# A change to a kernel

A Trainium2 kernel in raw Bass. Each change is traced through the code before it is run; then its result is given, and at the end why.

## The inputs

From the reference program:

~~~python
D_MODEL = 1024
BATCH = 1
SEQ = 256
DEPTH = 2
GRID_W = 64
CTX_LEN = 256
N_MIXERS = 2
N_A_LAYERS = (DEPTH + 1) // 2
N_B_LAYERS = DEPTH // 2
D_FF = 2816
N_MOD = 9
EPS = 1e-6
ROPE_BASE = 10000.0
Q_BLOCK = 128
NEG_INF = -1e30
A_HEADS = 8
A_HEAD_DIM = 64
A_V_DIM = 2 * A_HEAD_DIM
A_QKV_COLS = 3 * A_HEADS * A_V_DIM
A_WIDTH = A_HEADS * A_V_DIM
B_Q_HEADS = 16
B_KV_HEADS = 4
B_HEAD_DIM = 64
B_GROUP = B_Q_HEADS // B_KV_HEADS
B_QKV_COLS = (B_Q_HEADS + 2 * B_KV_HEADS) * B_HEAD_DIM
B_WIDTH = B_Q_HEADS * B_HEAD_DIM
WINDOW = 128
BAND_BLOCK = 128
DEPTH_2 = 1
N_HEADS_DIL = 6
N_HEADS_MOBA = 6
N_HEADS_MEM = 4
N_HEADS_MIX = N_HEADS_DIL + N_HEADS_MOBA + N_HEADS_MEM
HEAD_DIM = D_MODEL // N_HEADS_MIX
W_DIL = N_HEADS_DIL * HEAD_DIM
W_MOBA = N_HEADS_MOBA * HEAD_DIM
W_MEM = N_HEADS_MEM * HEAD_DIM
MIX_WIDTH = W_DIL + W_MOBA + W_MEM
IN_WIDTH = 3 * W_DIL + 3 * W_MOBA + W_MEM
DIL_CONFIGS = ((128, 1), (512, 4), (2048, 16))
MOBA_BLOCK = 256
MOBA_TOPK = 3
def setup_inputs(seed=0):
    out = dict(first_inputs(seed))
    for name, value in second_inputs(seed + 1).items():
        if name != "x":
            out[name + "_2"] = value
    return out
def setup_inputs(seed=0):
    import zlib
    import numpy as np
    out = dict(_drawn_inputs(seed))
    spreads = {}
    factors = {'a_q_gain': 2.822,
     'a_k_gain': 2.705,
     'b_q_gain': 7.103,
     'b_k_gain': 7.031,
     'b_sink': 8.0,
     'qg_dil_2': 5.651,
     'kg_dil_2': 5.344,
     'qg_moba_2': 5.583,
     'kg_moba_2': 5.316,
     'qg_mem_2': 4.609,
     'kg_mem_2': 4.853,
     'g_memtok_2': 3.481,
     'og_dil_2': 15.614,
     'og_moba_2': 15.169,
     'og_mem_2': 20.372,
     'g_ffn_2': 11.875}
    for name, (base, spread) in spreads.items():
        noise = np.random.default_rng([zlib.crc32(name.encode()), seed]).standard_normal(out[name].shape)
        drawn = base * np.exp(spread * noise) if base else spread * noise
        out[name] = jnp.asarray(drawn.astype(out[name].dtype))
    for name, factor in factors.items():
        out[name] = (out[name] * factor).astype(out[name].dtype)
    return out
~~~

## The kernel

This version passes the check below. Parts that the changes do not touch are left out, as marked.

~~~python
from contextlib import ExitStack
import concourse.bass as bass
# ... lines 3 to 8 stand in the diff
AX_X = mybir.AxisListType.X
P = 128
D = 1024
KC = D // P
NT = 256
HALVES = 2
FC = 22
WO_T = 3
R = 4
AHEAD = 3
HEAD = 64
# ... lines 20 to 27 left out
ADA_PART = (14, 14, 8)
# ... lines 29 to 31 left out
BATCH = {host: START_BATCHES + n for n, (host, _) in enumerate(ADA_HOST)}
SIDE_AT = {"wi0": 0, "wi1": 1}
BATCH_MAX = 11
C_AT = 2 * (BATCH_MAX - 1)
EXPERT_CHUNKS = 128
TOPK = 16
PEER_ROWS = 16
TOKENS_PER_GROUP = 4
# ... lines 40 to 45 stand in the diff
SMALL = {}
_at = 0
for _name, _n in (("a_q", 1), ("a_k", 1), ("a_sub", 1), ("b_q", 1), ("b_k", 1), ("dil_q", 1), ("dil_k", 1),
                  ("moba_q", 1), ("moba_k", 1), ("mem_q", 1), ("mem_k", 1), ("g_mix", KC), ("g_mem", KC),
                  ("og", KC), ("g_ffn", KC), ("one", 1), ("pick", 2 * KC - 1), ("sink", 16), ("lam", 4 * HEAD), ("c", 2 * KC),
                  ("ada_b", 2 * ADA_CHUNKS)):
    SMALL[_name] = (_at, _n)
    _at += _n
N_SMALL = _at
def stream_plan():
    at, first = 0, {}
    for name, n in (("ada0", ADA_TILES * ADA_PART[0]), ("wi0", 2 * FC), ("wo0", KC * WO_T), ("qkv_a", 24),
# ... lines 58 to 62 left out
        first[name] = at
        at += n
    return first, at
# ... lines 66 to 75 left out
def ring_plan():
    at, first = 0, {}
    for name, n in (("wi0", 2 * FC), ("wo0", KC * WO_T), ("qkv_a", 24),
# ... lines 79 to 84 left out
        first[name] = at
        at += n
    return first, at
RING, N_RING = ring_plan()
ADA_AT = [(RING[pair], RING[pair] + ADA_TILES * len(HOSTED[pair])) for pair in ("pair_a", "pair_b")]
# ... lines 90 to 93 left out
def ada_source(g):
    part = 0 if g < ADA_PART[0] else 1 if g < ADA_PART[0] + ADA_PART[1] else 2
    return FIRST[f"ada{part}"] + ADA_TILES * (g - sum(ADA_PART[:part]))
def program(nc, w_stream, x_in, mem_in, small_in, const_in, rope_in, fan_in, mask_in, bias_in, sub_in, gelu_dram, out):
    with ExitStack() as ctx:
        def sb(name, shape, at, dt=F32):
            return nc.alloc_sbuf_tensor_at(name, shape, dt, offset=at)
        def sem(name):
            return ctx.enter_context(nc.semaphore(name))
        KB = 1024
# ... lines 104 to 157 left out
        strip_sum = sb("strip_sum", [P, C_AT + 2], scratch + 22 * KB + 2016)
        cs = sb("cs", [P, KC, C_AT + STRIP], scratch + 25 * KB + 448)
        mem = sb("mem", [P, KC, NT], scratch + 27 * KB + 128)
        dens = sb("dens", [P, KC, 4, 2], scratch + 35 * KB + 128)
        o_sums = sb("o_sums", [P, KC, 4], scratch + 35 * KB + 384)
        o_root = sb("o_root", [P, KC, 4], scratch + 35 * KB + 512)
        G = sb("G", [P, P, NT], gates_at)
# ... lines 165 to 172 stand in the diff
        pw_hi = sb("pw_hi", [P, 2, NT], peer_at + 4 * KB, F32R)
        pw_lo = sb("pw_lo", [P, 2, NT], peer_at + 6 * KB, F32R)
        zeros = sb("zeros", [P, 512], peer_at + 12 * KB)
        ident_kept = sb("ident_kept", [P, P], peer_at + 14 * KB)
        sums_tok = sb("sums_tok", [P, 2, D], base)
        bank = [ctx.enter_context(nc.psum_tensor(f"bank{n}", [P, 512], F32)) for n in range(8)]
        in_loaded = sem("in_loaded")
# ... lines 180 to 226 left out
        def of(stage, name):
            key = f"{stage}_{name}"
            if key not in stage_sems:
                stage_sems[key] = sem(key)
            return stage_sems[key]
# ... lines 232 to 244 left out
        def modulated(layer, shift, scale):
            return (lambda c, half: mod_col(layer, scale, c, half)), (lambda c, half: mod_col(layer, shift, c, half))
# ... lines 247 to 251 left out
        for name, halves, groups, src, (scale, shift), summed in (
# ... lines 253 to 262 left out
            NORMS[name] = dict(halves=halves, groups=groups, src=src, scale=scale, shift=shift, summed=summed,
# ... lines 264 to 279 left out
        def piece_count(u, m, half=None):
            at = sum(len(pieces(n)) for n in range(u))
            return at + 1 + max(k for k, (row, hv) in enumerate(pieces(u)) if row == m and half in (None, hv, *hv))
# ... lines 283 to 298 left out
        def next_splits(stage, u, m):
            per = WO_T if stage[:2] == "wo" else 1
            tiles = [RING[stage] + per * m + k + AHEAD for k in range(per)]
# ... lines 302 to 374 left out
        def wi_steps(engine, f, step, unrolled=False):
# ... lines 376 to 480 left out
        def _(act):
            chain = [0]
            def link(ins):
                chain[0] += 1
                ins.then_inc(act_chain, 1)
                act.wait_ge(act_chain, chain[0])
            def split(t, i=0, per=0):
                if isinstance(i, int):
                    t, per = t + per * i, 0
                    if t >= N_RING or is_ada(t):
                        return
                s = t % R
                act.wait_ge(raw_loaded[s], 16 * (t // R + 1) + 16 * (per // R) * i)
                if t >= R or per:
                    act.wait_ge(tile_used, t - R + 1 + per * i)
                nc.scalar.activation(w_hi[:, s, :], raw[:, s, :], ACT.Copy).then_inc(hi_ready, 1)
            def batch_out(host):
# ... lines 498 to 501 left out
                nc.scalar.activation(batch_rows(host), STRIPS[host][:, :], ACT.Copy).then_inc(rows_ready, 1)
            def start_out(b):
                act.wait_ge(ada_done, b + 1)
                nc.scalar.activation(start_rows[:, b, :], bank[4 + b][:, :], ACT.Copy).then_inc(rows_ready, 1)
            def root_table():
                link(nc.scalar.activation(tiny[:, 9:10], tiny[:, 0:1], ACT.Sqrt))
            def norm_by_halves(name, split_next, between):
# ... lines 509 to 515 left out
                def high(step):
                    half, c = step // KC, step % KC
                    act.wait_ge(z_ready, n["chunk_at"] + step + 1)
                    nc.scalar.activation(H[:, half, 0, c, :], z_buf(c)[:, half_cols("LC"[half])], ACT.Identity,
                                         bias=n["shift"](c, half), scale=n["scale"](c, half)).then_inc(hh_ready, 1)
                rows = list(range(KC - late(u), KC))
# ... lines 522 to 535 left out
            def norm(name, before={}):
# ... lines 537 to 563 left out
                else:
                    at = 0
                    for g, (chunks, size) in enumerate(n["groups"]):
                        for c in chunks:
# ... lines 568 to 570 left out
                            nc.scalar.activation(cols(stage_sq[:, at % 2, :], hv), n["src"](c), ACT.Square,
                                                 scale=size ** -0.5).then_inc(sq_ready, 1)
# ... lines 573 to 584 left out
            def squares(update, m, halves):
# ... lines 586 to 590 left out
                nc.scalar.activation(to.rearrange("p (a n) -> p a n", a=2) if halves == "LC" else to, src, ACT.Square,
                                     scale=D ** -0.5).then_inc(x_sq_ready, 1)
# ... lines 593 to 628 left out
            def project(stage):
# ... lines 630 to 640 left out
                for k, t in enumerate(tiles):
# ... lines 642 to 652 left out
                    if t["kind"] == "n":
# ... lines 654 to 656 left out
                        nc.scalar.activation(stage_sq[:, y % 2, 0:w], proj_bank(k)[:, 0:w], ACT.Square,
                                             scale=HEAD ** -0.5).then_inc(of(stage, "sq_ready"), 1)
# ... lines 659 to 661 left out
            def attend_a():
# ... lines 663 to 690 left out
                def root(n, heads):
                    act.wait_ge(of("pair_a", "var_ready"), n + 1)
                    part = o_root[:, heads[0]:heads[-1] + 1, :]
                    nc.scalar.activation(part, part, ACT.Sqrt).then_inc(of("pair_a", "root_ready"), 1)
                def high(c):
                    act.wait_ge(of("pair_a", "o_turned"), c + 1)
                    nc.scalar.activation(h_ap(0, c, "LC"), cols(head_bank(c), "LC"), ACT.Identity, bias=tiny[:, 1:2],
                                         scale=sm("a_sub")).then_inc(of("pair_a", "oh_ready"), 1)
                last = len(units_a)
                splits = after_ada("pair_a")
                for u in range(last + LAG + 1):
# ... lines 702 to 711 left out
                    if u == last + 1:
                        split(splits[1])
                        split(splits[2])
                    p = values_due(u, 0)
                    if p is not None:
# ... lines 717 to 722 left out
            def attend(pair):
                plan = PAIRS[pair]
                units, per = plan["units"], plan["per"]
                def exps(u):
# ... lines 727 to 732 left out
                    for c in range(2):
                        ins = nc.scalar.activation(probs[:, u % 3, c, 0:n], logits[:, u % 2, c, 0:n], ACT.Exp,
                                                   bias=tiny[:, 16 + 2 * (u % 2) + c:17 + 2 * (u % 2) + c], scale=1.0,
# ... lines 736 to 740 left out
                def copies(u):
# ... lines 742 to 747 left out
                    for c in range(2):
                        to = pT[:, p % 2, c * D:c * D + nk * NT].rearrange("p (k q) -> p k q", k=nk)[
                            :, :, q * P:(q + 1) * P]
                        ins = nc.scalar.activation(to, bank[4 + c][:, 0:hi].rearrange("p (k q) -> p k q", q=P),
                                                   ACT.Copy)
                    ins.then_inc(of(pair, "pT_ready"), 1)
                def o_out(p):
                    act.wait_ge(of(pair, "pv_ready"), p + 1)
                    if pair == "pair_b":
                        nc.scalar.activation(H[:, 0, 0, p, :], value_bank(pair, p)[:, 0:NT], ACT.Copy
                                             ).then_inc(of(pair, "o_ready"), 1)
                    else:
                        nc.scalar.activation(Qc[:, p, :], value_bank(pair, p)[:, 0:NT], ACT.Copy
# ... lines 761 to 770 left out
                for t in after_ada(pair):
                    split(t)
            def project_out(stage, halves, update):
# ... lines 774 to 779 left out
                for m in range(KC):
                    for t in next_splits(stage, update, m)[0]:
                        split(t)
# ... lines 783 to 792 left out
            for c in range(KC):
                nc.scalar.activation(cols(x_squares[:, c, :], "LC"), X[:, :, c, :], ACT.Square, scale=D ** -0.5
                                     ).then_inc(x_squared, 1)
            def first_half():
                start_out(0)
                for n in range(AHEAD):
                    split(RING["wi0"] + n)
# ... lines 800 to 827 left out
            nc.scalar.activation(H[:, 1, 0, :, :], mem[:, :, :], ACT.Copy).then_inc(mem_split, 1)
# ... lines 829 to 841 left out
            t0 = RING["peer"]
            t1, t2 = t0 + EARLY_CHUNKS, t0 + 2 * EARLY_CHUNKS
            def gelu_table():
                link(nc.scalar.activation(tiny_gelu, zeros[:, 0:1], ACT.Gelu))
            tiny_gelu = gelu_in[:, 0, 0:1]
            gelu_table()
            def early(i, q, first=False, at=0):
                split(t0 + at + q + AHEAD, i, R)
                act.wait_ge(tile_used, t0 + at + q + 1 + R * i)
                if not first:
# ... lines 852 to 855 left out
                act.dma_start(gelu_dram[bass.ds(c, 1)].rearrange("o p n -> p (o n)"), gelu[:, q, :]
# ... lines 857 to 859 left out
            with act.Fori(1, EXP_CHUNKS // R) as i:
# ... lines 861 to 864 left out
            gelu_table()
            with act.Fori(0, (ROUTE_CHUNKS - EXP_CHUNKS) // R) as i:
                for q in range(R):
                    early(i, q, at=EXP_CHUNKS)
            for n in range(3):
                act.wait_ge(of("peer", "idx_tr"), n + 1)
                nc.scalar.activation(idx_T[:, n, :], bank[n][:, 0:NT], ACT.Copy).then_inc(of("peer", "idx_ready"), 1)
# ... lines 872 to 879 stand in the diff
                if not (first and q == 0):
                    gates_out(k - 1, (q - 1) % R, TOKENS_PER_GROUP * (k - 1))
            for q in range(R):
                spread_step(0, q, True)
            with act.Fori(1, SPREAD_GROUPS // R) as i:
                for q in range(R):
                    spread_step(i, q)
            gates_out(SPREAD_GROUPS - 1, R - 1, TOKENS_PER_GROUP * (SPREAD_GROUPS - 1))
            def load_gelu(i, q):
                act.dma_start(gelu_in[:, q, :], gelu_dram[bass.ds(R * i + q, 1)].rearrange("o p n -> p (o n)")
# ... lines 890 to 894 left out
            def hi_of(c, b):
                act.wait_ge(of("peer", "w_ready"), c + 1)
                nc.scalar.activation(pw_hi[:, b, :], pw[:, b, :], ACT.Copy).then_inc(of("peer", "w_hi"), 1)
            hi_of(0, 0)
            def early_v(i, q, last):
# ... lines 900 to 902 left out
                split(t1 + q + AHEAD, i, R)
                if not last:
                    load_gelu(i + 1, q)
            with act.Fori(0, EARLY_CHUNKS // R - 1) as i:
# ... lines 907 to 913 left out
            for b in range(2):
                split(t2 + b + AHEAD)
# ... lines 916 to 918 left out
            def two_chunks(i):
                for b in range(2):
                    t = t2 + 2 + 2 * b
                    c = EARLY_CHUNKS + 2 * i + 2 + b
                    split(t + AHEAD, i, 4)
                    act.wait_ge(tile_used, t + 1 + 4 * i)
                    gelu_of(c, b)
                    split(t + 1 + AHEAD, i, 4)
                    act.wait_ge(tile_used, t + 2 + 4 * i)
                    hi_of(c, b)
            with act.Fori(0, (EXPERT_CHUNKS - EARLY_CHUNKS) // 2 - 2) as i:
# ... lines 930 to 932 left out
            for dh in range(2):
                nc.scalar.activation(sums_tok[:, 0, dh * 512:(dh + 1) * 512], bank[dh][:, :], ACT.Copy
                                     ).then_inc(of("peer", "act_tok"), 1)
        @block.vector
        def _(dve):
            chain = [0]
            def link(ins):
                chain[0] += 1
                ins.then_inc(dve_chain, 1)
                dve.wait_ge(dve_chain, chain[0])
            def split(t, i=0, per=0):
                if isinstance(i, int):
                    t, per = t + per * i, 0
                    if t >= N_RING or is_ada(t):
                        return
                s = t % R
                dve.wait_ge(hi_ready, split_at(t) + 1 + per * i)
                nc.vector.tensor_tensor(w_lo[:, s, :], raw[:, s, :], w_hi[:, s, :].bitcast(F32), ALU.subtract
                                        ).then_inc(lo_ready, 1)
            def batch_store(host):
# ... lines 953 to 957 left out
                nc.vector.tensor_tensor(to, src, added[:, :, :, None].to_broadcast([P, n, 4, 2]), ALU.add
                                        ).then_inc(mod_stored, 1)
            def start_store(b):
# ... lines 961 to 963 left out
                for n in range(2):
                    g = ADA_ORDER[2 * b + n]
                    ins = nc.vector.tensor_tensor(to[:, g, :, :], src[:, n, :, :],
                                                  added[:, g, :][:, :, None].to_broadcast([P, 4, 2]), ALU.add)
                ins.then_inc(mod_stored, 1)
            def norm(name, after={}):
# ... lines 970 to 972 left out
                def low(c):
                    dve.wait_ge(hh_ready, n["chunk_at"] + c + 1)
                    y = z_buf(c)
                    if n["shift"] is not None:
                        dve.wait_ge(y_ready, n["shifted_at"] + c + 1)
                        y = stage_y[:, c % 2, :]
                    nc.vector.tensor_tensor(h_ap(1, c, hv), cols(y, hv), h_ap(0, c, hv).bitcast(F32), ALU.subtract
                                            ).then_inc(hl_ready, 1)
                for g, (chunks, _) in enumerate(n["groups"]):
                    rs = stage_rs[:, g % 2, :]
                    dve.wait_ge(rs_ready, n["group_at"] + g + 1)
                    link(nc.vector.reciprocal(rs[:, 0:w], rs[:, 0:w]))
                    for c in chunks:
                        if c >= 4:
                            dve.wait_ge(hl_ready, n["chunk_at"] + c - 3)
                        if n["shift"] is None:
                            ins = nc.vector.scalar_tensor_tensor(out=cols(z_buf(c), hv), in0=n["src"](c),
                                                                 scalar=n["scale"](c, 0), in1=cols(rs, hv),
                                                                 op0=ALU.mult, op1=ALU.mult)
                        else:
                            ins = nc.vector.tensor_tensor(cols(z_buf(c), hv), n["src"](c), cols(rs, hv), ALU.mult)
# ... lines 994 to 1000 left out
            def norm_by_halves(name, split_next, rest_of_update):
                n = NORMS[name]
                def turn_rs(half):
                    dve.wait_ge(rs_ready, n["group_at"] + half + 1)
                    link(nc.vector.reciprocal(stage_rs[:, half, 0:NT], stage_rs[:, half, 0:NT]))
                def z(step):
# ... lines 1007 to 1009 left out
                    nc.vector.tensor_tensor(z_buf(c)[:, half_cols("LC"[half])], X[:, half, c, :], stage_rs[:, half, 0:NT],
                                            ALU.mult).then_inc(z_ready, 1)
                def low(step):
# ... lines 1013 to 1015 left out
                    nc.vector.tensor_tensor(H[:, half, 1, c, :], stage_y[:, c % 2, half_cols("LC"[half])],
                                            H[:, half, 0, c, :].bitcast(F32), ALU.subtract).then_inc(hl_ready, 1)
                turn_rs(0)
                z(0)
                for t in split_next[:-1]:
                    split(t)
                z(1)
                low(0)
                split(split_next[-1])
# ... lines 1025 to 1046 left out
            def late_rows(stage, u, half, gate, per):
                for m in range(KC - late(u), KC):
                    if half == "L":
                        dve.wait_ge(half_done, late_count(u, m))
                    else:
                        dve.wait_ge(tile_used, RING[stage] + per * (m + 1))
                    update(m, "LC".index(half), late_bank(u, m, half)[:, half_cols(half)],
                           gate(m, "LC".index(half))).then_inc(x_done, 1)
            def rows_out(stage, u, gate, per):
                halves, n = UPDATES[u]
                for m in range(KC):
# ... lines 1058 to 1061 left out
                    if m < KC - n:
                        dve.wait_ge(tile_used, RING[stage] + per * (m + 1))
# ... lines 1064 to 1068 left out
            def ffn(f, layer, which, halves, up):
                w = width(halves)
                t0, t1 = RING[f"wi{f}"], RING[f"wo{f}"]
                def chunks(i, side, done):
                    for jj in range(2):
# ... lines 1074 to 1081 left out
                        nc.vector.tensor_tensor(stage_y[:, jj, 0:w], stage_raw[:, jj, 0:w], bank[2 * jj + 1][:, 0:w],
                                                ALU.mult).then_inc(a_ready, 1)
# ... lines 1084 to 1105 left out
            def project(stage):
# ... lines 1107 to 1114 left out
                def scaled(k):
# ... lines 1116 to 1123 left out
                    nc.vector.scalar_tensor_tensor(out=to, in0=stage_raw[:, k % 2, 0:w], scalar=sm(t["gain"]), in1=rs,
                                                   op0=ALU.mult, op1=ALU.mult).then_inc(of(stage, "y_ready"), 1)
# ... lines 1126 to 1162 left out
            def attend_a():
# ... lines 1164 to 1190 left out
                def variance(heads):
                    part = slice(heads[0], heads[-1] + 1)
# ... lines 1193 to 1197 left out
                def turn_root(n, heads):
                    part = o_root[:, heads[0]:heads[-1] + 1, :]
# ... lines 1200 to 1247 left out
            def attend(pair):
                plan = PAIRS[pair]
                units, per = plan["units"], plan["per"]
                def maxima(u):
# ... lines 1252 to 1272 left out
                    nc.vector.tensor_scalar(tiny[:, 16 + 2 * b:18 + 2 * b], top, -1.0, None,
                                            ALU.mult).then_inc(of(pair, "max_ready"), 1)
# ... lines 1275 to 1288 left out
                def low(p):
                    dve.wait_ge(of(pair, "o_ready"), p + 1)
                    nc.vector.tensor_tensor(H[:, 0, 1, p, :], value_bank(pair, p)[:, 0:NT], H[:, 0, 0, p, :].bitcast(F32),
                                            ALU.subtract).then_inc(of(pair, "ol_ready"), 1)
# ... lines 1293 to 1311 left out
            nc.vector.tensor_copy(ident_kept[:, :], ident).then_inc(of("peer", "ident_kept"), 1)
# ... lines 1313 to 1321 left out
            def adjust(layer, ones_more, halved, chunks=range(KC)):
                for which in ones_more:
                    part = mod[:, layer, which * KC + chunks[0]:which * KC + chunks[-1] + 1, :]
                    ins = nc.vector.tensor_scalar(part, part, 1.0, None, ALU.add)
                for which in halved:
                    part = mod[:, layer, which * KC:(which + 1) * KC, :]
                    ins = nc.vector.tensor_scalar(part, part, 0.5, None, ALU.mult)
                return ins
            def first_norm():
                n = NORMS["pre0"]
                rs = stage_rs[:, 0, :]
                def z(c):
                    if c >= 4:
                        dve.wait_ge(hl_ready, c - 3)
                    nc.vector.tensor_tensor(cols(z_buf(c), "LC"), X[:, :, c, :], cols(rs, "LC"), ALU.mult).then_inc(z_ready, 1)
                def shifted(c):
                    for half in range(HALVES):
                        ins = nc.vector.tensor_scalar(stage_y[:, c % 2, half * NT:(half + 1) * NT],
                                                      z_buf(c)[:, half * NT:(half + 1) * NT], n["scale"](c, half),
                                                      n["shift"](c, half), ALU.mult, ALU.add)
                    ins.then_inc(y_ready, 1)
                def low(c):
                    dve.wait_ge(y_ready, c + 1)
                    dve.wait_ge(hh_ready, c + 1)
                    nc.vector.tensor_tensor(h_ap(1, c, "LC"), cols(stage_y[:, c % 2, :], "LC"), h_ap(0, c, "LC").bitcast(F32),
                                            ALU.subtract).then_inc(hl_ready, 1)
# ... lines 1348 to 1360 left out
                link(nc.vector.reciprocal(rs, rs))
# ... lines 1362 to 1365 left out
                split(RING["wi0"])
                low(0)
                split(RING["wi0"] + 1)
                split(RING["wi0"] + 2)
# ... lines 1370 to 1408 left out
            nc.vector.tensor_tensor(H[:, 1, 1, :, :], mem[:, :, :], H[:, 1, 0, :, :].bitcast(F32), ALU.subtract
# ... lines 1410 to 1419 left out
            def best16(rows):
                def each(op):
                    for row in rows:
                        ins = op(*row)
                    link(ins)
# ... lines 1425 to 1429 left out
            own_lows = [n for n in range(ROUTE_CHUNKS) if not any(n in steps for steps in POOL_LOWS)]
            def route_low(n):
                t = RING["peer"] + AHEAD + n
                if n == 0 or n - 1 not in own_lows:
                    dve.wait_ge(lo_ready, split_at(t))
                split(t)
            dve.wait_ge(of("peer_q", "z_ready"), PEER_ROWS)
            best16([(S[:, t, r, :], top_v[:, t, r, :], top_i[:, t, r, :]) for t in range(2) for r in range(PEER_ROWS)])
            link(nc.vector.tensor_copy(top_f[:, :, :, :], top_i[:, :, :, :]))
            for t in range(2):
                pair = top_v[:, t, :, :].rearrange("p (h a) k -> p h a k", a=2)
                for h in range(8):
                    ins = nc.vector.tensor_tensor(
                        cand[:, t, h, :].rearrange("p (a b) -> p a b", a=TOPK),
                        pair[:, h, 0, :][:, :, None].to_broadcast([P, TOPK, TOPK]),
                        pair[:, h, 1, :][:, None, :].to_broadcast([P, TOPK, TOPK]), ALU.add)
                    if h % 4 == 3:
                        route_low(own_lows[2 * t + h // 4])
            link(ins)
# ... lines 1449 to 1453 left out
            link(ins)
            link(nc.vector.tensor_copy(half_f[:, :, :, :], half_i[:, :, :, :]))
            for t in range(2):
                ins = nc.vector.tensor_tensor(gate_tok[:, t, :].rearrange("p (h k) -> p h k", k=TOPK),
                                              best_v[:, t, :, :], best_v[:, t, :, 0:1].to_broadcast([P, 8, TOPK]),
                                              ALU.subtract)
            link(ins)
            nc.vector.tensor_copy(best_v[:, :, :, :].rearrange("p t h k -> p t (h k)"), gate_tok[:, :, :]
                                  ).then_inc(of("peer", "top_ready"), 1)
            count = iota[:, 0:TOPK]
            dve.wait_ge(of("peer", "iota_ready"), 1)
            for t in range(2):
                for a in range(2):
                    for n in own_lows[4 + 4 * (2 * t + a):][:2]:
                        route_low(n)
                    link(nc.vector.tensor_tensor(
                        match[:, :, :, :],
                        half_f[:, t, a, :].rearrange("p (h k) -> p h k", k=TOPK)[:, :, :, None].to_broadcast(
                            [P, 8, TOPK, TOPK]),
                        count[:, None, None, :].to_broadcast([P, 8, TOPK, TOPK]), ALU.is_equal))
                    keys = top_f[:, t, :, :].rearrange("p (h a) j -> p h a j", a=2)[:, :, a, :]
                    link(nc.vector.tensor_tensor(match[:, :, :, :], match[:, :, :, :],
                                                 keys[:, :, None, :].to_broadcast([P, 8, TOPK, TOPK]), ALU.mult))
# ... lines 1477 to 1480 left out
                    link(ins)
# ... lines 1482 to 1485 left out
                ins = nc.vector.tensor_reduce(gate_sum[:, 0, t, :], best_v[:, t, :, :], AX_X, ALU.add)
            link(ins)
            link(nc.vector.reciprocal(gate_sum[:, 1, :, :], gate_sum[:, 0, :, :]))
            for t in range(2):
                ins = nc.vector.tensor_tensor(gate_tok[:, t, :].rearrange("p (h k) -> p h k", k=TOPK),
                                              best_v[:, t, :, :],
                                              gate_sum[:, 1, t, :][:, :, None].to_broadcast([P, 8, TOPK]), ALU.mult)
# ... lines 1493 to 1512 stand in the diff
                for q in range(R):
                    onehots(i, q, False)
            t0 = RING["peer"]
            t1, t2 = t0 + EARLY_CHUNKS, t0 + 2 * EARLY_CHUNKS
            def weight(c, b, src):
                nc.vector.tensor_tensor(pw[:, b, :], src, G[:, c, :], ALU.mult).then_inc(of("peer", "w_ready"), 1)
            def weight_low(c, b):
                dve.wait_ge(of("peer", "w_hi"), c + 1)
                nc.vector.tensor_tensor(pw_lo[:, b, :], pw[:, b, :], pw_hi[:, b, :].bitcast(F32), ALU.subtract
# ... lines 1522 to 1525 left out
            dve.wait_ge(of("peer", "gates"), NT // TOKENS_PER_GROUP)
# ... lines 1527 to 1529 left out
            def early_v(i, last):
                for q in range(R):
# ... lines 1532 to 1535 left out
                    split(t1 + q + AHEAD, i, R)
            with dve.Fori(0, EARLY_CHUNKS // R - 1) as i:
# ... lines 1538 to 1543 left out
            for b in range(2):
                split(t2 + b + AHEAD)
                late_weight(EARLY_CHUNKS + b, b)
            def two_chunks(i):
                for b in range(2):
                    t = t2 + 2 + 2 * b
                    split(t + AHEAD, i, 4)
                    split(t + 1 + AHEAD, i, 4)
                    late_weight(EARLY_CHUNKS + 2 * i + 2 + b, b)
            with dve.Fori(0, (EXPERT_CHUNKS - EARLY_CHUNKS) // 2 - 2) as i:
# ... lines 1554 to 1564 left out
        def _(pool):
            def norm_by_halves(name):
                n = NORMS[name]
                for step in range(2 * KC):
# ... lines 1569 to 1573 left out
                    nc.gpsimd.tensor_scalar(stage_y[:, c % 2, cut], z_buf(c)[:, cut], n["scale"](c, half),
                                            n["shift"](c, half), ALU.mult, ALU.add).then_inc(y_ready, 1)
            def norm(name):
                n = NORMS[name]
                for c in range(KC):
# ... lines 1579 to 1581 left out
                    for b in range(len(n["halves"])):
                        half = "LC".index(n["halves"][b])
                        cut = slice(b * NT, (b + 1) * NT)
                        ins = nc.gpsimd.tensor_scalar(stage_y[:, c % 2, cut], z_buf(c)[:, cut], n["scale"](c, half),
                                                      n["shift"](c, half), ALU.mult, ALU.add)
                    ins.then_inc(y_ready, 1)
            def project(stage):
                for t in PROJ[stage]:
# ... lines 1590 to 1595 left out
                    nc.gpsimd.tensor_tensor(stage_z[:, 1, 0:w], stage_y[:, y % 2, 0:w], rope[:, 0, 0:w], ALU.mult
                                            ).then_inc(of(stage, "cos_ready"), 1)
            def low_parts(steps):
                for n in steps:
                    t = RING["peer"] + AHEAD + n
# ... lines 1601 to 1603 left out
                    nc.gpsimd.tensor_tensor(w_lo[:, t % R, :], raw[:, t % R, :], w_hi[:, t % R, :].bitcast(F32),
                                            ALU.subtract).then_inc(lo_ready, 1)
# ... lines 1606 to 1611 left out
                    project(name)
                elif NORMS[name]["by_halves"]:
                    norm_by_halves(name)
                else:
                    norm(name)
            pool.wait_ge(of("peer_q", "z_ready"), PEER_ROWS)
            nc.gpsimd.iota(iota[:, :], [[1, P]], base=0, channel_multiplier=0, allow_small_or_imprecise_dtypes=True
# ... lines 1619 to 1624 stand in the diff
                cut = slice(block_at * P, (block_at + 1) * P)
                nc.tensor.matmul(to, w_hi[:, s, cut], hi, start=first, stop=False, skip_group_check=True)
                nc.tensor.matmul(to, w_hi[:, s, cut], lo, start=False, stop=False, skip_group_check=True)
                return nc.tensor.matmul(to, w_lo[:, s, cut], hi, start=False, stop=last, skip_group_check=True)
            def product(to, t, halves, i=0, per=0):
                pe.wait_ge(lo_ready, split_at(t) + 1 + per * i)
                for k in range(KC):
# ... lines 1632 to 1634 left out
            def strips(to, n, tile, row, first):
                for k in range(2):
                    at = STRIP * ((2 * n + k) % 4)
                    ins = nc.tensor.matmul(to[at:at + STRIP, :], cs[:, 2 * n + k, C_AT - 2 * row:C_AT - 2 * row + STRIP],
                                           tile[:, k * 512:(k + 1) * 512], start=first and n < 2, stop=n >= 2, skip_group_check=True)
                return ins
            def turn(to, rows, n):
                for j in range(4):
                    ins = nc.tensor.matmul(to[:, 2 * n * j:2 * n * (j + 1)], rows[:, j * P:(j + 1) * P], selector(n),
# ... lines 1644 to 1671 left out
            def sums(name):
# ... lines 1673 to 1675 left out
                for g, (chunks, _) in enumerate(n["groups"]):
# ... lines 1677 to 1693 left out
            def first_by_halves(name, targets, t0):
                n = NORMS[name]
                for step in range(2 * KC):
                    half, k = step // KC, step % KC
                    pe.wait_ge(hl_ready, n["chunk_at"] + step + 1)
                    for at, to in enumerate(targets):
# ... lines 1700 to 1707 left out
            def first_products(name, targets, t0, halves):
# ... lines 1709 to 1713 left out
                for k in range(KC):
                    pe.wait_ge(hl_ready, NORMS[name]["chunk_at"] + k + 1)
                    for n, to in enumerate(targets):
# ... lines 1717 to 1720 left out
            def first_chunks(chunks):
                t0 = RING["wi0"]
                for k in chunks:
                    pe.wait_ge(hl_ready, k + 1)
                    for n in range(AHEAD):
# ... lines 1726 to 1730 left out
            def ffn(f, name, halves, update):
                w = width(halves)
                t0, t1 = RING[f"wi{f}"], RING[f"wo{f}"]
                def steps(i, side, done):
                    if isinstance(i, int) and i == 0:
                        if f:
                            first_products(name, bank[0:AHEAD], t0, halves)
# ... lines 1738 to 1745 left out
                        if side is not None:
                            side_product(f, side, 0)
                        product(bank[AHEAD], t0 + AHEAD, halves)
                        if side is not None:
                            side_product(f, side, 1)
                        return
                    for q in range(4):
# ... lines 1753 to 1755 left out
                        if side is not None and q % 2 == 0:
# ... lines 1757 to 1779 left out
                rows(update, row)
            def rows(update, row):
# ... lines 1782 to 1843 left out
            def attend_a():
# ... lines 1845 to 1847 left out
                def scores(u):
# ... lines 1849 to 1852 left out
                    for c in range(2):
                        rows = slice(HEAD * c, HEAD * (c + 1))
# ... lines 1855 to 1867 left out
                def values(p):
# ... lines 1869 to 1872 left out
                    for q in range(4):
                        cut = slice(q * P, (q + 1) * P)
                        first = unit_keys("pair_a", q)[0] // P
# ... lines 1876 to 1880 left out
                for u in range(last + LAG + 1):
# ... lines 1882 to 1884 left out
                    if p is not None:
# ... lines 1886 to 1902 left out
            def first_heads(targets, t0):
                turn_heads(range(4))
                for k in range(KC):
                    pe.wait_ge(of("pair_a", "ol_ready"), k + 1)
                    for n, to in enumerate(targets):
# ... lines 1908 to 1914 left out
            def attend(pair):
# ... lines 1916 to 1922 left out
                def scores(u):
# ... lines 1924 to 1927 left out
                    for c in range(2):
                        rows = slice(HEAD * c, HEAD * (c + 1))
                        keys = {"pair_b": K, "pair_c": Kc}[pair][rows, p // 2 if pair == "pair_b" else p,
                                                                              lo:hi]
                        ins = nc.tensor.matmul(bank[2 * (u % 2) + c][:, 0:hi - lo], q_of[rows, p, q * P:(q + 1) * P], keys,
# ... lines 1933 to 1962 left out
                for u in range(len(units) + LAG + 1):
# ... lines 1964 to 1972 left out
                    if g is not None:
                        ada_product(pair, g, ada_half(u))
            def project_out(stage, halves, update, name=None):
                t0 = RING[stage]
                if stage == "out_a":
                    first_heads(bank[4:4 + AHEAD], t0)
                elif name:
                    first_products(name, bank[4:4 + AHEAD], t0, halves)
                def row(m, half, sums_at=None):
                    if name and m < AHEAD:
# ... lines 1983 to 1994 left out
                rows(update, row)
# ... lines 1996 to 2023 left out
            t0 = RING["peer"]
            t1, t2 = t0 + EARLY_CHUNKS, t0 + 2 * EARLY_CHUNKS
            pe.wait_ge(of("peer_q", "z_ready"), PEER_ROWS)
            def early_up(i, q, first=False, at=0):
                if not (first and q < 2):
# ... lines 2029 to 2032 left out
            with pe.Fori(1, ROUTE_CHUNKS // R) as i:
                for q in range(R):
                    early_up(i, q)
            pe.wait_ge(of("peer", "routed"), 1)
            for n in range(3):
                for t in range(2):
                    src = sel[:, n, t, :] if n < 2 else gate_tok[:, t, :]
                    ins = nc.tensor.transpose(bank[n][:, t * P:(t + 1) * P], src, ident)
# ... lines 2041 to 2054 stand in the diff
                spread(0, q, True)
            with pe.Fori(1, SPREAD_GROUPS // R) as i:
                for q in range(R):
                    early_up(i, q, at=ROUTE_CHUNKS)
                    spread(i, q, False)
            pe.wait_ge(of("peer", "ident_kept"), 1)
            pe.wait_ge(of("peer", "gates"), SPREAD_GROUPS)
# ... lines 2062 to 2076 left out
            with pe.Fori(0, EARLY_CHUNKS // R) as i:
# ... lines 2078 to 2081 left out
            with pe.Fori(0, (EXPERT_CHUNKS - EARLY_CHUNKS) // 2 - 1) as i:
# ... lines 2083 to 2089 left out
            for c in range(KC):
                dh, cut = c // 4, slice(c * P, (c + 1) * P)
                for half, got in enumerate(("act_tok", "dve_tok")):
# ... lines 2093 to 2096 left out
def kernel(**inputs):
# ... lines 2098 to 2102 left out
    def blocks(w):
        n = w.shape[1] // P
        return w.reshape(KC, P, n, P).transpose(2, 1, 0, 3).reshape(n, P, D)
    def ffn_in(w):
        n = w.shape[1] // 2
# ... lines 2108 to 2116 left out
    first = EARLY_CHUNKS
    experts = [*up[:first], *down[:first], up[first], up[first + 1]]
    for c in range(first + 2, EXPERT_CHUNKS):
# ... lines 2120 to 2123 left out
    ada = np.split(ada, ADA_TILES * np.cumsum(ADA_PART)[:-1])
# ... lines 2125 to 2131 left out
    assert w_stream.shape[0] == N_TILES
# ... lines 2133 to 2149 left out
    assert small.shape[1] == N_SMALL
# ... lines 2151 to 2182 left out
    for name in arrays:
        arrays[name] = np.ascontiguousarray(arrays[name], dtype=f32)
        args[name] = nc.dram_tensor(f"{name}_dram", arrays[name].shape, F32, kind="ExternalInput").ap()
# ... lines 2186 to 2191 left out
~~~

## The check

Each version is built for the chip and then run in the instruction-level simulator with its race detector on. The run must end, and the outputs must be finite and agree with the reference within bounds. A version can fail by a data race, a semaphore race, a deadlock, NaN or inf, wrong values, a read of memory that it has not written, or a refusal by the build. The simulator fills memory that was never written with NaN and refuses most reads of bytes that still belong to an earlier tile. The race detector takes semaphore waits and drains, with what follows from them, as order. Queue order serves between TensorE's matmuls and transposes, except in the row-tile case below; on another engine it does not order a compute instruction's write after an earlier compute instruction's read, whatever the distance. It also counts as data races, when nothing orders them, two engines on one PSUM bank and 32-partition quadrant, reads included; two matmuls from different row tiles of one tiling mode into one bank and quadrant; and two Pool instructions in which different Q7 cores both read or both write the same 16 partitions, the cores being counted from each operand's start partition. A wait on an engine's compute instruction covers its earlier compute instructions. Most reads of SBUF or PSUM bytes last written under another tensor's name are refused, padding included.

## Change 1, to the kernel above

~~~diff
--- before.py
+++ after.py
@@ -3,6 +3,7 @@
 from concourse import mybir
 F32 = mybir.dt.float32
 F32R = mybir.dt.float32r
+F16 = mybir.dt.float16
 U32 = mybir.dt.uint32
 ACT = mybir.ActivationFunctionType
 ALU = mybir.AluOpType
@@ -40,6 +41,7 @@
 ROUTE_CHUNKS = 44
 EXP_CHUNKS = 32
 SPREAD_GROUPS = 256 // TOKENS_PER_GROUP
+GATE_SCALE = 2.0 ** 15
 EARLY_CHUNKS = ROUTE_CHUNKS + SPREAD_GROUPS
 POOL_LOWS = (range(0, 13), range(17, 27))
 UPDATES = (("LC", 1), ("LC", 2), ("LC", 1), ("LC", 1), ("L", 0), ("L", 0), ("L", 0))
@@ -165,8 +167,11 @@
         peer_at = gates_at + 128 * KB
         idx_T = sb("idx_T", [P, 3, NT], peer_at)
         iota = sb("iota", [P, P], peer_at + 3 * KB)
-        spread1 = sb("spread1", [P, 2, TOKENS_PER_GROUP, P], peer_at + 4 * KB)
-        spread2 = sb("spread2", [P, 2, TOKENS_PER_GROUP, P], peer_at + 8 * KB)
+        gated_hi = sb("gated_hi", [P, 2, TOKENS_PER_GROUP, P], peer_at + 4 * KB, F16)
+        gated_lo = sb("gated_lo", [P, 2, TOKENS_PER_GROUP, P], peer_at + 6 * KB, F16)
+        key_cols = sb("key_cols", [P, 2, TOKENS_PER_GROUP, P], peer_at + 8 * KB, F16)
+        key_rows = sb("key_rows", [P, TOKENS_PER_GROUP, P], peer_at + 10 * KB, F16)
+        gate_16 = sb("gate_16", [P, 2, NT], peer_at + 11 * KB, F16)
         gelu = sb("gelu", [P, R, NT], base + 56 * KB)
         gelu_in = sb("gelu_in", [P, R, NT], base + 60 * KB)
         pw = sb("pw", [P, 2, NT], peer_at + 2 * KB)
@@ -872,8 +877,8 @@
             def gates_out(k, b, tok):
                 act.wait_ge(of("peer", "spread"), k + 1)
                 nc.scalar.activation(G[:, :, bass.ds(tok, TOKENS_PER_GROUP)],
-                                     bank[b][:, :].rearrange("p (q e) -> p e q", q=TOKENS_PER_GROUP), ACT.Copy
-                                     ).then_inc(of("peer", "gates"), 1)
+                                     bank[b][:, :].rearrange("p (q e) -> p e q", q=TOKENS_PER_GROUP), ACT.Copy,
+                                     scale=1.0 / GATE_SCALE).then_inc(of("peer", "gates"), 1)
             def spread_step(i, q, first=False):
                 k = R * i + q
                 early(i, q, at=ROUTE_CHUNKS)
@@ -1493,20 +1498,25 @@
             ins.then_inc(of("peer", "routed"), 1)
             dve.wait_ge(of("peer", "idx_ready"), 3)
             dve.wait_ge(lo_ready, split_at(RING["peer"] + ROUTE_CHUNKS + AHEAD))
+            link(nc.vector.tensor_scalar(gate_16[:, 0, :], idx_T[:, 2, :], GATE_SCALE, None, ALU.mult))
+            link(nc.vector.scalar_tensor_tensor(out=gate_16[:, 1, :], in0=idx_T[:, 2, :], scalar=GATE_SCALE,
+                                                in1=gate_16[:, 0, :], op0=ALU.mult, op1=ALU.subtract))
             def onehots(i, q, first):
                 k = R * i + q
+                tok = TOKENS_PER_GROUP * k
+                shape = [P, TOKENS_PER_GROUP, P]
+                nc.vector.tensor_tensor(key_rows[:, :, :], iota[:, None, :].to_broadcast(shape),
+                                        idx_T[:, 0, bass.ds(tok, TOKENS_PER_GROUP)][:, :, None].to_broadcast(shape),
+                                        ALU.is_equal).then_inc(of("peer", "rows"), 1)
+                split(RING["peer"] + ROUTE_CHUNKS + q + AHEAD, i, R)
                 if not (first and q < 2):
                     dve.wait_ge(of("peer", "spread"), k - 1)
-                tok = TOKENS_PER_GROUP * k
-                shape = [P, TOKENS_PER_GROUP, P]
-                nc.vector.tensor_tensor(spread2[:, q % 2, :, :], iota[:, None, :].to_broadcast(shape),
-                                        idx_T[:, 1, bass.ds(tok, TOKENS_PER_GROUP)][:, :, None].to_broadcast(shape),
-                                        ALU.is_equal)
-                for n in range(TOKENS_PER_GROUP):
-                    ins = nc.vector.tensor_scalar(spread1[:, q % 2, n, :], iota[:, :], idx_T[:, 0, bass.ds(tok + n, 1)],
-                                                  idx_T[:, 2, bass.ds(tok + n, 1)], ALU.is_equal, ALU.mult)
+                dve.wait_ge(of("peer", "rows"), k + 1)
+                for part, to in enumerate((gated_hi, gated_lo)):
+                    ins = nc.vector.tensor_tensor(
+                        to[:, q % 2, :, :], key_rows[:, :, :],
+                        gate_16[:, part, bass.ds(tok, TOKENS_PER_GROUP)][:, :, None].to_broadcast(shape), ALU.mult)
                 ins.then_inc(of("peer", "gated"), 1)
-                split(RING["peer"] + ROUTE_CHUNKS + q + AHEAD, i, R)
             for q in range(R):
                 onehots(0, q, True)
             with dve.Fori(1, SPREAD_GROUPS // R) as i:
@@ -1619,6 +1629,20 @@
                            ).then_inc(of("peer", "iota_ready"), 1)
             for steps in POOL_LOWS:
                 low_parts(steps)
+            pool.wait_ge(of("peer", "idx_ready"), 3)
+            def columns(i, q, first):
+                k = R * i + q
+                if not (first and q < 2):
+                    pool.wait_ge(of("peer", "spread"), k - 1)
+                shape = [P, TOKENS_PER_GROUP, P]
+                nc.gpsimd.tensor_tensor(key_cols[:, q % 2, :, :], iota[:, None, :].to_broadcast(shape),
+                                        idx_T[:, 1, bass.ds(TOKENS_PER_GROUP * k, TOKENS_PER_GROUP)][:, :, None].to_broadcast(shape),
+                                        ALU.is_equal).then_inc(of("peer", "columns"), 1)
+            for q in range(R):
+                columns(0, q, True)
+            with pool.Fori(1, SPREAD_GROUPS // R) as i:
+                for q in range(R):
+                    columns(i, q, False)
         @block.tensor
         def _(pe):
             def passes(to, s, block_at, hi, lo, first, last):
@@ -2041,14 +2065,16 @@
                 ins.then_inc(of("peer", "idx_tr"), 1)
             def spread(i, q, first):
                 k = R * i + q
+                pe.wait_ge(of("peer", "columns"), k + 1)
                 pe.wait_ge(of("peer", "gated"), k + 1)
                 if first:
                     pe.wait_ge(of("peer", "idx_ready"), 3)
                 else:
                     pe.wait_ge(of("peer", "gates"), k - 3)
                 for n in range(TOKENS_PER_GROUP):
-                    ins = nc.tensor.matmul(bank[q][:, n * P:(n + 1) * P], spread2[:, q % 2, n, :],
-                                           spread1[:, q % 2, n, :], start=True, stop=True)
+                    for gated in (gated_hi, gated_lo):
+                        ins = nc.tensor.matmul(bank[q][:, n * P:(n + 1) * P], key_cols[:, q % 2, n, :],
+                                               gated[:, q % 2, n, :], start=gated is gated_hi, stop=gated is gated_lo)
                 ins.then_inc(of("peer", "spread"), 1)
             for q in range(R):
                 early_up(0, q, at=ROUTE_CHUNKS)
~~~

### Trace

1. Hunks in order.
 - F16 is added.
 - GATE_SCALE = 2^15 is added.
 - spread1/spread2 (4..12 KB of the peer area) become gated_hi, gated_lo, key_cols, key_rows and gate_16, all fp16.
 - ACT gates_out gains scale 1/GATE_SCALE (reads banks 0..3, writes G, increments "gates").
 - DVE builds gate_16, then key_rows per group (semaphore "rows"), then gated_hi/gated_lo (semaphore "gated"); split moves between them.
 - Pool gains columns(), writing key_cols and incrementing "columns".
 - PE spread waits for "columns" and issues two matmuls per token instead of one.

2. Space. gated_hi is 2·4·128·2 = 2048 bytes, so 4..6 KB; gated_lo 6..8; key_cols 8..10; key_rows 4·128·2 = 1024 bytes, 10..11; gate_16 2·256·2 = 1024 bytes, 11..12. zeros starts at 12 KB. Nothing new crosses a neighbour. pw_hi (4..6) and pw_lo (6..8) overlay the gated tiles, as they overlaid spread1 before. pw at 2..4 KB overlays idx_T[:, 2] and iota.

3. Can the later expert phase overwrite bytes that Pool still reads? DVE does `dve.wait_ge(of("peer", "gates"), NT // TOKENS_PER_GROUP)`, which is 64. Gate copy 64 waits for spread 64, and spread(63) waited for columns 64. All Pool reads of iota and idx_T and all matmul reads of the fp16 tiles are therefore finished. That overlay is closed.

4. Operands. Pool reads iota and idx_T in SBUF and writes SBUF, so no PSUM is involved. DVE tensor_scalar, scalar_tensor_tensor and tensor_tensor have SBUF operands at partition 0, and fp16 outputs go to SBUF. The matmul operands are both fp16, output fp32 in bank q, 128 columns. Byte starts are even: gate_16 sliced at tok·2 bytes is a multiple of 8.

5. Values. A gate is normalised by its sum, so at most 1; scaled it is at most 32768, finite in fp16. gate_16[:, 1] holds the rounding remainder of fp32 minus fp16. A product with a 0/1 comparison is exact. The two matmuls rebuild the gate to about 22 bits, and ACT divides by 2^15. key_cols indexes idx_T[:, 1] as stationary operand, as spread2 did, and key_rows uses idx_T[:, 0], as spread1 did. Rows and columns of G keep their meaning.

6. PSUM. For n = 0..3, hi has start=True and lo has stop=True on the same columns. The next n's start clears has_written bits of the bank, but pair n is already complete and the Trainium skill (PSUM) says only bits are cleared, not data. No open group is hurt. Bank reuse: k=4 on bank 0 waits for gates ≥ 1, gate copy 0. k=63 waits for 60, copy 59 on bank 3. Ordered.

7. Pool. `pool.wait_ge(of("peer", "idx_ready"), 3)` precedes the first read of idx_T. Its read of iota, written by Pool itself, follows this chain: idx_ready comes from ACT after idx_tr, from PE after "routed", from DVE after its iota_ready wait. The iota is complete. The cores work on their own 16 partitions on both sides.
 key_cols slot q%2: k=2 waits for spread ≥ 1, so spread(0) has read slot 0; k=33 waits for 32, so spread(31) has read slot 1; k=63 waits for 62, so spread(61) is done. The write of columns(k-2) is also covered, because that spread waited for columns k-1. PE at k waits for columns k+1 before reading. Closed.

8. Deadlock. Pool k=2 needs spread(0), which needs columns 1, gated 1 and early tiles. DVE split(q) of group k now stands before the spread wait, needing hi_ready only, so it asks for less than before. ACT early(i, q) precedes gates_out(k-1); PE early_up precedes spread. At k=4 PE wants gates 1, which ACT issues in spread_step(1). No cycle appears in printed lines.

9. gated tiles. At k=2 DVE waits for spread ≥ 1 before rewriting slot 0; at k=63 for 62. The PE reads of slot q%2 are finished. The gated increment sits on the lo multiply, and a wait on it covers the hi multiply. gate_16 is written under two link() calls, so its readers follow complete writes.

10. key_rows as a read after write. At group k the compare increments "rows" to k+1 and `dve.wait_ge(of("peer", "rows"), k + 1)` precedes the two multiplies. Group 0 waits for 1, group 33 for 34, group 63 for 64. Closed.

11. key_rows as a write after read. The tensor is declared `[P, TOKENS_PER_GROUP, P]`: a single buffer with no q%2. What separates the multiplies of group k, which read it, from the compare of group k+1, which writes it?
 DVE order for k=0 and k=1: compare 0, split, wait rows 1, multiply hi 0, multiply lo 0 (gated 1), compare 1, split, wait rows 2. Between multiply lo 0 and compare 1 stands nothing.
 Earlier waits cannot help: rows 1 is met by compare 0, before the multiplies.
 For k=33 to 34: waits reached are spread ≥ 32 and rows ≥ 34. Spread 32 means spread(31) finished, which implies gated 32, so multiplies up to group 31. Rows 34 covers DVE instructions up to compare 33, hence multiplies of group 32. The multiplies of group 33 are covered by neither, and compare 34 rewrites all 1024 bytes.
 Group 62 to 63 is the same: rows 63 reaches the multiplies of group 61 only.

12. Does DVE order itself supply this order? The split moved between compare and multiplies, and its hi_ready wait at k+1 comes after compare k+1. The race rule stated for the check says that queue order on an engine other than TensorE does not order a write after an earlier read, whatever the distance. The Trainium skill (Vector engine) describes a drain between ops as a start-to-start gap and not as a visibility fence, so it supplies no ordering wait. The old form had no such tile: spread1 and spread2 were rewritten only behind the spread wait.

13. Weighing. Layout, values, deadlock, PSUM and the Pool handshakes hold. The unordered pair on key_rows is present on every schedule, first at group 1, before any output exists. The forecast is a data race report on key_rows between the group-k multiplies and the group-k+1 compare.

Verdict before the run: it fails with a data race (chance of passing: 10 in 100).

### Result

The version was refused by the build.

~~~text
AssertionError: tensor_tensor on nc.gpsimd: is_equal with in0 dt.float32, in1 dt.float32 and out dt.float16 has no Pool-engine datapath: with a floating-point out the Pool engine runs only pow, or add, subtract and mult on floating-point inputs (neuron-cc: NCC_IBIR766 "the Pool engine only supports pow/add/subtract/mult for float TensorTensor", or NCC_IXCG966 / NCC_IXCG083 when in0 is a 32- or 64-bit integer); use nc.vector.tensor_tensor
  line 2214, in kernel: program(nc, **args)
  line 1574, in program: @block.gpsimd
  line 1642, in _: columns(0, q, True)
  line 1638, in columns: nc.gpsimd.tensor_tensor(key_cols[:, q % 2, :, :], iota[:, None, :].to_broadcast(shape),
~~~

## Trying a fix

The build refuses `nc.gpsimd.tensor_tensor` in `columns`, first called as `columns(0, q, True)`: `ALU.is_equal` on the fp32 `iota` and `idx_T` with the fp16 output `key_cols` has no Pool datapath. Step 4 checked only memories and byte starts. The change set this off by moving the second comparison from DVE to Pool. A repair can supply the same 0/1 fp16 tile from DVE, which already does so for `key_rows`. The comparison moves behind DVE's `spread` wait, `gated` then covers it, and the Pool loop and the `columns` wait go. The other Pool arithmetic printed is mult, add or subtract. The build stopped before the race on `key_rows` from step 11 could show; a wait for `gated` at k, before compare k, closes that too.

~~~diff
--- before.py
+++ after.py
@@ -1506,4 +1506,6 @@
                 tok = TOKENS_PER_GROUP * k
                 shape = [P, TOKENS_PER_GROUP, P]
+                if not (first and q == 0):
+                    dve.wait_ge(of("peer", "gated"), k)
                 nc.vector.tensor_tensor(key_rows[:, :, :], iota[:, None, :].to_broadcast(shape),
                                         idx_T[:, 0, bass.ds(tok, TOKENS_PER_GROUP)][:, :, None].to_broadcast(shape),
@@ -1512,4 +1514,7 @@
                 if not (first and q < 2):
                     dve.wait_ge(of("peer", "spread"), k - 1)
+                nc.vector.tensor_tensor(key_cols[:, q % 2, :, :], iota[:, None, :].to_broadcast(shape),
+                                        idx_T[:, 1, bass.ds(tok, TOKENS_PER_GROUP)][:, :, None].to_broadcast(shape),
+                                        ALU.is_equal)
                 dve.wait_ge(of("peer", "rows"), k + 1)
                 for part, to in enumerate((gated_hi, gated_lo)):
@@ -1630,18 +1635,4 @@
             for steps in POOL_LOWS:
                 low_parts(steps)
-            pool.wait_ge(of("peer", "idx_ready"), 3)
-            def columns(i, q, first):
-                k = R * i + q
-                if not (first and q < 2):
-                    pool.wait_ge(of("peer", "spread"), k - 1)
-                shape = [P, TOKENS_PER_GROUP, P]
-                nc.gpsimd.tensor_tensor(key_cols[:, q % 2, :, :], iota[:, None, :].to_broadcast(shape),
-                                        idx_T[:, 1, bass.ds(TOKENS_PER_GROUP * k, TOKENS_PER_GROUP)][:, :, None].to_broadcast(shape),
-                                        ALU.is_equal).then_inc(of("peer", "columns"), 1)
-            for q in range(R):
-                columns(0, q, True)
-            with pool.Fori(1, SPREAD_GROUPS // R) as i:
-                for q in range(R):
-                    columns(i, q, False)
         @block.tensor
         def _(pe):
@@ -2066,5 +2057,4 @@
             def spread(i, q, first):
                 k = R * i + q
-                pe.wait_ge(of("peer", "columns"), k + 1)
                 pe.wait_ge(of("peer", "gated"), k + 1)
                 if first:
~~~

No Pool comparison remains. `key_cols` slot q % 2 is rewritten only after `spread` reaches k - 1, and PE reads it only after `gated` reaches k + 1. Compare k now waits for multiply k - 1, whose increment came earlier on DVE, so no cycle arises. Space is unchanged. The remaining risks are another dtype rule on the fp16 operands and an unseen reader of the peer area; both look small. Chance of passing: 85 in 100.

The patched version passed the check.

The run confirms that the build accepts the patched lines and that the check finds no race, deadlock or wrong value; the patched version was not run on a chip. The patch cures the refusal but gives up the overlap of Pool's comparison with DVE. The `gated` wait was not tested alone. The try's "Step 4 checked only memories and byte starts" is too narrow: that step also says "The matmul operands are both fp16".

## Why change 1 failed

The deciding rule comes from the message: in a `tensor_tensor` with a floating-point output the Pool engine runs only pow, or add, subtract and mult on floating-point inputs. Before the change both comparisons were issued through `nc.vector`, so the rule did not apply to them.

The second fault rests on the check's rule that queue order on DVE does not order a write after an earlier read. The old `spread1` and `spread2` had two slots each and were rewritten only behind the "spread" wait; the single-buffered `key_rows` had no such wait.

On a chip. The build refuses this version, so no program exists and nothing reaches a chip.

The trace in hindsight. Step 4 is true as far as it goes but left out the deciding test: "Pool reads iota and idx_T in SBUF and writes SBUF, so no PSUM is involved." It never asked whether Pool can run `ALU.is_equal` with a floating-point output. The printed diff had the operation, the F16 declaration of `key_cols` and the engine `nc.gpsimd`. The kernel's other printed Pool arithmetic uses only `ALU.mult`, `ALU.add` and `ALU.subtract`, a hint but not a rule.

Steps 11 to 13 found an unordered rewrite of `key_rows` behind its readers. By the check's rule that reasoning stands, but no run showed the race, since the build stopped first. The forecast of a data race report in step 13 and in the verdict was therefore wrong about how the version fails. The patched version does not have the unordered rewrite: before each compare after the first it waits for "gated" to reach k.

Step 5's "about 22 bits" is too broad. For small scaled gates the fp16 remainder becomes subnormal and keeps fewer bits, with a tiny absolute error.

To carry over. When an elementwise operation is added to or moved onto `nc.gpsimd`, check its ALU operation together with its input and output dtypes against what Pool runs, before tracing semaphores: here `is_equal` with a floating-point output is refused, while by the message's rule `mult` on floating-point inputs is allowed.
